# A change to a kernel

A Trainium2 kernel in raw Bass. Each change is traced through the code before it is run; then its result is given, and at the end why.

## The inputs

From the reference program:

~~~python
D_MODEL = 1024
BATCH = 1
SEQ = 512
DEPTH = 1
DEC_BATCH = 8
DEC_SEQ = 1
PAST_LEN = 2048
PAGE_SIZE = 128
H_A = 4
DK_A = 128
DV_A = 128
W_QK_A = H_A * DK_A
W_V_A = H_A * DV_A
C_CONV = 2 * W_QK_A + W_V_A
CONV_W = 4
CHUNK = 64
H_B = 8
HD_B = 64
W_B = H_B * HD_B
MOBA_BLOCK = 256
MOBA_TOPK = 3
Q_BLOCK = 64
ROPE_THETA = 500000.0
ROT_DIM = HD_B // 4
D_FF = 4 * D_MODEL
EPS = 1e-6
SPLIT_SIZES = (C_CONV, W_V_A, H_A, H_A, W_B, W_B, W_B, D_MODEL, D_MODEL)
N_IN = C_CONV + W_V_A + 2 * H_A + 3 * W_B + 2 * D_MODEL
F32 = jnp.float32
kernel_name = 'hybrid_gated_delta_moba_step'
_drawn_inputs = setup_inputs
def setup_inputs(seed: int = 0) -> dict:
    key = jax.random.key(seed)
    keys = jax.random.split(key, 20)
    n_pages = PAST_LEN // PAGE_SIZE
    n_pool = (DEC_BATCH * n_pages * 5) // 4
    def normal(k, shape, scale):
        return jax.random.normal(k, shape, F32) * scale
    def gain(k, shape):
        return 1.0 + normal(k, shape, 0.02)
    perm = jax.random.permutation(keys[4], n_pool)
    page_table = perm[:DEC_BATCH * n_pages].reshape(DEC_BATCH, n_pages).astype(jnp.int32)
    dt = jnp.exp(jax.random.uniform(keys[9], (DEPTH, H_A), F32, math.log(1e-3), math.log(1e-1)))
    return {
        'x_prompt': normal(keys[0], (BATCH, SEQ, D_MODEL), 1.0),
        'x_sample': normal(keys[1], (DEC_BATCH, DEC_SEQ, D_MODEL), 1.0),
        'cache_k': normal(keys[2], (DEPTH, n_pool, PAGE_SIZE, H_B, HD_B), 1.0),
        'cache_v': normal(keys[3], (DEPTH, n_pool, PAGE_SIZE, H_B, HD_B), 1.0),
        'page_table': page_table,
        'state_delta': normal(keys[5], (DEPTH, DEC_BATCH, H_A, DK_A, DV_A), 0.05),
        'state_conv': normal(keys[6], (DEPTH, DEC_BATCH, CONV_W - 1, C_CONV), 1.0),
        'norm1_w': gain(keys[7], (DEPTH, D_MODEL)),
        'w_in': normal(keys[8], (DEPTH, D_MODEL, N_IN), D_MODEL ** -0.5),
        'conv_w': normal(keys[10], (DEPTH, CONV_W, C_CONV), CONV_W ** -0.5),
        'a_log': jnp.log(jax.random.uniform(keys[11], (DEPTH, H_A), F32, 1.0, 16.0)),
        'dt_bias': dt + jnp.log(-jnp.expm1(-dt)),
        'delta_norm_w': gain(keys[12], (DEPTH, DV_A)),
        'w_proj_a': normal(keys[13], (DEPTH, W_V_A, D_MODEL), W_V_A ** -0.5),
        'w_proj_b': normal(keys[14], (DEPTH, W_B, D_MODEL), W_B ** -0.5),
        'w_out': normal(keys[15], (DEPTH, D_MODEL, D_MODEL), D_MODEL ** -0.5),
        'norm2_w': gain(keys[16], (DEPTH, D_MODEL)),
        'w_up': normal(keys[17], (DEPTH, D_MODEL, D_FF), D_MODEL ** -0.5),
        'w_down': normal(keys[18], (DEPTH, D_FF, D_MODEL), D_FF ** -0.5),
        'norm_f_w': gain(keys[19], (D_MODEL,)),
    }
def setup_inputs(seed=0):
    import zlib
    import numpy as np
    out = dict(_drawn_inputs(seed))
    spreads = {}
    factors = {'delta_norm_w': 65.478,
     'norm2_w': 9.353,
     'norm_f_w': 23.397,
     'cache_k': 4.447,
     'cache_v': 4.073}
    for name, (base, spread) in spreads.items():
        noise = np.random.default_rng([zlib.crc32(name.encode()), seed]).standard_normal(out[name].shape)
        drawn = base * np.exp(spread * noise) if base else spread * noise
        out[name] = jnp.asarray(drawn.astype(out[name].dtype))
    for name, factor in factors.items():
        out[name] = (out[name] * factor).astype(out[name].dtype)
    return out
~~~

## The kernel

This version passes the check below. Parts that the changes do not touch are left out, as marked.

~~~python
from contextlib import ExitStack
import numpy as np
import concourse.bass as bass
from concourse import mybir
ALU = mybir.AluOpType
ACT = mybir.ActivationFunctionType
AX = mybir.AxisListType
F32 = mybir.dt.float32
F32R = mybir.dt.float32r
I32 = mybir.dt.int32
U8 = mybir.dt.uint8
P = 128
DM = 1024
SEQ = 512
NS = 8
NT = SEQ + NS
KT = DM // P
PAST = 2048
PAGE = 128
NPAGE = PAST // PAGE
HA, DA = 4, 128
CC = 3 * HA * DA
CW = 4
HB, DB = 8, 64
# ... lines 25 to 30 left out
EPS = 1e-6
# ... lines 32 to 35 left out
NA = HB * SEQ // P
# ... lines 37 to 43 left out
U_GATE = N1
U_MERGE = U_GATE + 16
U_OUT = U_MERGE + 8
GATES_EARLY = 3
U_MLP = U_OUT + 8
NU = U_MLP + 64
# ... lines 50 to 55 stand in the diff
LAG = 4
TURN_AFTER = 3
VALUES = {"sums": 1, "decays": 1, "products": 1, "start": 1, "right": 1, "inverse_k": 1, "new_v": 1, "new_state": 1,
          "normalise": 1, "turn_out": 1}
def delta_order():
    slots = [[(stage, c) for c in range(p, NCH, 2) for stage in STAGES] for p in range(2)]
# ... lines 62 to 72 left out
R_N1, R_N2, R_CW, R_DN, R_N = 0, 8, 16, 64, 65
# ... lines 74 to 96 left out
class Link:
    def __init__(self, eng, sem):
        self.eng, self.sem, self.n = eng, sem, 0
    def __call__(self, ins):
        self.n = self.n + 1
        ins.then_inc(self.sem, 1)
        self.eng.wait_ge(self.sem, self.n)
def hybrid_step(nc, const_f, const_m, x_prompt, x_sample, cache_k, cache_v, page_table, state_delta, state_conv,
# ... lines 105 to 107 left out
    ht_dram = nc.dram_tensor("ht_dram", [P, KT, NT], F32, kind="Internal").ap()
    xp, xs = x_prompt[0], x_sample.rearrange("b s d -> (b s) d")
    ck = cache_k[0].rearrange("n l h d -> n l (h d)")
    cv = cache_v[0].rearrange("n l h d -> n l (h d)")
    with ExitStack() as ctx:
        pos = [16512]
        def at(name, shape, dt=F32, offset=None):
            size = int(np.prod(shape[1:])) * (1 if dt == U8 else 4)
            if offset is None:
                offset = pos[0]
                pos[0] += (size + 31) // 32 * 32
            return nc.alloc_sbuf_tensor_at(name, shape, dt, offset=offset)
# ... lines 120 to 123 left out
        w_high = at("w_high", [P, 2, KT, P], F32R)
        w_low = at("w_low", [P, 2, KT, P], F32R)
# ... lines 126 to 128 left out
        xh = at("xh", [P, KT, NT], F32R)
        xl = at("xl", [P, KT, NT], F32R)
        ht_at = pos[0]
        ht = at("ht", [P, KT, NT])
        gate_a = at("gate_a", [P, 8, NT], F32, ht_at)
        probt = at("probt", [P, 2, 512], F32, ht_at + 6 * NT * 4)
        cf = at("cf", [P, K_N])
        cm = at("cm", [P, 2, LEVELS, P], U8)
        fw = at("fw", [P, R_N])
# ... lines 138 to 140 left out
        ss = at("ss", [P, 8])
        rstd = at("rstd", [P, 8])
# ... lines 143 to 161 left out
        s1 = at("s1", [P, 64])
# ... lines 163 to 169 left out
        rb = at("rb", [P, NT])
# ... lines 171 to 184 left out
        junk = at("junk", [P, DM], F32, r2 + 16640)
        xn = at("xn", [P, 2, NT], F32, r2 + 16640 + 4096)
        r1 = pos[0]
        ring = at("ring", [P, 4, 2, WB], F32, r1)
        lg = at("lg", [P, NS, HB, NPAGE], F32, r1 + 16384)
        mtv = at("mtv", [P, 4, WB], F32, r1 + 20480)
        cmf = at("cmf", [P, 2, LEVELS, P], F32, r1 + 20480)
        vnew = at("vnew", [P, HA, DA], F32, r1 + 20480)
        st = at("st", [P, 2, HA, DA], F32, r1 + 22528)
        vb0 = at("vb0", [P, WB], F32, r1 + 26624)
# ... lines 195 to 200 stand in the diff
        mq = at("mq", [P, 2, NT], F32, r1 + 67712)
        pre = at("pre", [P, 2, 3 + SEQ], F32, r1 + 71872)
        cvr = at("cvr", [P, 2, SEQ], F32, r1 + 76000)
        scr = at("scr", [3 * NS, CC], F32, r1 + 71872)
        baf = at("baf", [8, NT], F32, r1 + 80128)
        qt = at("qt", [P, 4, SEQ], F32, r1 + 61568)
        kt = at("kt", [P, 4, SEQ], F32, r1 + 69760)
        prob = at("prob", [P, 2, 512], F32, r1 + 77952)
        d0 = r1 + 61568
# ... lines 210 to 224 left out
        sqh = at("sqh", [P, 2, NT], F32, r1 + 33280)
        ssum = at("ssum", [P, NT], F32, r1 + 37440)
        rel = at("rel", [P, 2, NT], F32, r1 + 39520)
        uu = at("uu", [P, 2, NT], F32, r1 + 43680)
        wf = at("wf", [P, DM], F32, r1 + 61568)
        yy = at("yy", [P, 2, DM], F32, r1 + 65664)
        assert r1 + 82208 <= 229376, r1 + 82208
        ps = ctx.enter_context(nc.psum_tensor("ps", [P, 8 * 512], F32))
        def bank(b, n=512, rows=P):
            return ps[0:rows, b * 512:b * 512 + n]
        def unit_ps(b):
            return ps[:, b * 1024 + 256:b * 1024 + 256 + NT]
        ident, ones = cf[:, K_ID:K_ID + P], cf[:, K_ONE:K_ONE + P]
        def sem(name):
            return ctx.enter_context(nc.semaphore(name))
# ... lines 240 to 255 stand in the diff
            qgt_out ktr_turned kt_out kk_sums an_ready qk_sums qkt_ready d_ready e_turned e_out lv_q0 lv_q1 lv_q_out0 lv_q_out1
            lv_e0 lv_e1 lv_e_out0 lv_e_out1 lv_d0 lv_d1 lv_d_out0 lv_d_out1 wt_sums wt_out vn_sums vn_new o_sums s_sums s_out osq_out on_ms on_root
            on_ready on_turned on_gated ona_h_out ona_l_out sm_t1 sm_outer sm_outer_out gate_out mix_ready
            mh_out ml_out h_out sq2_out ssum_ready hx_h hx_l rel_out relsq_out uu_ready uh_out ul_out yt_turned
# ... lines 260 to 271 stand in the diff
        once_at = {name: (engine, i) for engine, steps in once.items() for i, name in enumerate(steps)}
        once_done = dict.fromkeys(once, 0)
        def did(name):
            engine, i = once_at[name]
            assert once_done[engine] == i, name
            once_done[engine] += 1
            return once_sem[engine], 1
        def done(name):
            engine, i = once_at[name]
            return once_sem[engine], i + 1
        def w_source(u):
            def cut(w, row, col):
                return w[row:row + 512, col:col + P].rearrange("(k p) m -> p k m", p=P)
# ... lines 285 to 296 left out
        def load_unit(eng, u):
            if u >= 4:
                eng.wait_ge(S_lo, u - 3)
            for half, src in enumerate(w_source(u)):
                eng.dma_start(w_raw[:, u % 4, 4 * half:4 * half + 4, :], src).then_inc(w_landed[u % 4], 16)
        S_hi, S_lo = w_split_hi, w_split_lo
        def split_high(act, u, base=0):
            s = u % 4
            act.wait_ge(w_landed[s], 32 * (u // 4 + 1) + base * 8)
            if not isinstance(base, int) or base + u >= 2:
                act.wait_ge(unit_done, base + (u - 1))
            act.activation(w_high[:, u % 2], w_raw[:, s], ACT.Copy).then_inc(S_hi, 1)
        def split_low(dve, u, base=0):
            dve.wait_ge(S_hi, base + (u + 1))
            dve.tensor_tensor(w_low[:, u % 2], w_raw[:, u % 4], w_high[:, u % 2].bitcast(F32),
                              ALU.subtract).then_inc(S_lo, 1)
        def product(pe, u, out, rhs_h, rhs_l, ks=range(KT), before_k=None, first=0, whole=None):
            n, last = whole or len(ks), None
            for i, k in enumerate(ks):
                if before_k is not None:
                    before_k(i)
                for w, x in ((w_high, rhs_h), (w_high, rhs_l), (w_low, rhs_h)):
                    for a, b in ((0, 256), (256, NT)):
                        last = pe.matmul(out[:, a:b], w[:, u % 2, k, :], x[:, i, a:b],
                                         start=(first + i == 0 and w is w_high and x is rhs_h),
                                         stop=(first + i == n - 1 and w is w_low), skip_group_check=True)
# ... lines 323 to 328 stand in the diff
            return (GATES_EARLY - 1) * KT * (n + 1) // NA
        def low_done(i):
            return S["v_low_dve" if i % 2 else "v_low_pool"], i // 2 + 1
# ... lines 332 to 349 stand in the diff
            npool = cache_k.shape[1]
            def stream(cache, first, base, b=None):
                for r in range(8):
                    if b is not None:
                        taken, count = low_done(r + 4)
                        sp.wait_ge(taken, b * 4 + (count - 4))
                    elif r >= 4 or not first:
# ... lines 357 to 376 left out
            for u in range(U_GATE + 12, U_MLP):
                load_unit(sp, u)
                if u == U_GATE + 12:
                    sp.wait_ge(S["s_out"], NCH)
                    sp.dma_start(sd_prompt[0, 0].rearrange("h d e -> d h e"), st[:, NCH % 2]).then_inc(stored, 16)
                if u == U_MERGE + 4:
                    sp.wait_ge(S["sm_outer_out"], 8)
                    sp.dma_start(sd_sample[0].rearrange("b h d e -> d (b h) e"), state[:]).then_inc(stored, 16)
                if u >= U_OUT:
                    j = u - U_OUT
                    sp.wait_ge(S["mix_ready"], j + 1)
                    sp.dma_start(ht[:, j], ht_dram[:, j]).then_inc(ht_landed, 16)
# ... lines 389 to 399 left out
            sp.dma_start(wf[:], bc(norm_f_w.rearrange("(o n) -> o n", o=1), [P, DM])).then_inc(wf_landed, 16)
            for t in range(5):
                sp.wait_ge(S["y_out"], t + 1)
                if t < 4:
                    sp.dma_start(y_prompt[0, t * P:(t + 1) * P, :], yy[:, t % 2]).then_inc(stored, 16)
                else:
                    sp.dma_start(y_sample.rearrange("b s d -> (b s) d"), yy[0:NS, 0]).then_inc(stored, 16)
                if t < 3:
                    sp.wait_ge(stored, 16 * (4 + t))
            sp.wait_ge(stored, 16 * 8)
            sp.wait_ge(stored_kv, 16 * 4)
            sp.wait_ge(stored_cs, 16 * 2)
        @block.gpsimd
        def _(g):
            g.wait_ge(S["qb_out"], NS)
# ... lines 415 to 424 left out
            def values(n):
                for i in range(values_done[0], min(values_done[0] + n, GROUPS)):
                    if i % 2 == 0:
                        g.wait_ge(S["v_high_out"], i + 1)
                        g.tensor_tensor(v_low[:, i % 2], ring[:, i % 4].rearrange("p g c -> p (g c)"),
                                        v_high[:, i % 2].bitcast(F32), ALU.subtract).then_inc(S["v_low_pool"], 1)
                values_done[0] += n
            values(1)
            for stage, c in delta_order():
                values(VALUES.get(stage.rstrip("0123456789"), 0))
                if stage == "turn":
                    q, k, vv = (by_head(tm[:, c, i * 512:(i + 1) * 512]) for i in range(3))
                    if c == 0:
                        g.wait_ge(*done("gate_ready"))
# ... lines 439 to 445 left out
                    g.wait_ge(g_own, c + 1)
                    g.wait_ge(S["ktr_turned"], c + 1)
                    g.tensor_tensor(k, k, wide(ckb[:, c]), ALU.mult).then_inc(S["k_ready"], 1)
            values(GROUPS)
        @block.scalar
# ... lines 451 to 477 stand in the diff
                    act.wait_ge(*done("masks_out"))
                src = bank(4 + m % 2).rearrange("p (t c) -> p t c", t=4)
                dst = mtqk[:, :, m * P:(m + 1) * P] if m < 8 else mtv[:, :, (m - 8) * P:(m - 7) * P]
                A(dst, src, ACT.Copy).then_inc(S["mt_out"], 1)
            def conv_turned_out(j):
                act.wait_ge(S["tm_turned"], j + 1)
                A(tm[:, :, j * P:(j + 1) * P], bank(4 + j % 2).rearrange("p (t c) -> p t c", t=4), ACT.Copy)\
# ... lines 485 to 488 left out
            m_of = {u: (j if kind == "q" else 4 + j if kind == "k" else 8 + j)
                    for u, (kind, j, _) in enumerate(UNITS1) if kind in "qkv"}
            for u, (kind, j, _) in enumerate(UNITS1):
                if u + 5 < U_GATE + 4:
                    load_unit(act, u + 5)
                split_high(act, u + 2)
                act.wait_ge(unit_done, u + 1)
                if kind in "qkv":
# ... lines 497 to 503 stand in the diff
                        act.wait_ge(S["vn_out"], j + 1)
                elif kind == "ba":
                    A(baf[:], unit_ps(u % 2)[0:8, :], ACT.Copy).then_inc(unit_out, 1)
                elif kind == "c":
                    if j == 0:
                        act.wait_ge(*done("scr_out"))
                        act.wait_ge(*done("pre_zero"))
                    if j >= 2:
                        act.wait_ge(S["conv_out"], j - 1)
                    link(A(pre[:, j % 2, 3:3 + SEQ], unit_ps(u % 2)[:, 0:SEQ], ACT.Copy))
                    A(tail[:, j], unit_ps(u % 2)[:, SEQ - 3:NT], ACT.Copy).then_inc(unit_out, 1)
# ... lines 515 to 518 left out
                else:
                    A(zs[:, j], unit_ps(u % 2), ACT.Silu).then_inc(unit_out, 1)
                    if j == 0:
                        silu(11)
                        conv_turned_out(10)
                    if j == 1:
                        conv_turned_out(11)
                if u in (5, 6):
                    for b in range(4 * (u - 5), 4 * (u - 5) + 4):
                        act.wait_ge(S["qb_sums"], b + 1)
# ... lines 529 to 534 stand in the diff
                        .then_inc(stored_kv, 16)
                    act.dma_start(k_sample[0].rearrange("b s h d -> (b s) (h d)"), mts[:, WB:2 * WB])\
                        .then_inc(stored_kv, 16)
                if u == 14:
                    A(beta[:], ba[:, :, 0:HA], ACT.Sigmoid).then_inc(*did("sig_out"))
                    link(A(alog[:], alog[:], ACT.Exp))
                    act.wait_ge(*done("sp_in"))
                    link(A(gt[:], gt[:], ACT.Exp, scale=-1.0))
                    A(gt[:], gt[:], ACT.Ln, bias=1.0).then_inc(*did("sp_out"))
                if u == 15:
                    act.wait_ge(S["mt_out"], 12)
                    act.wait_ge(S["mts_out"], 12)
                    act.dma_start(v_prompt[0, 0].rearrange("(t p) h d -> p t (h d)", p=P), mtv[:])\
                        .then_inc(stored_kv, 16)
                    act.dma_start(v_sample[0].rearrange("b s h d -> (b s) (h d)"), mts[:, 2 * WB:])\
                        .then_inc(stored_kv, 16)
            def gate(n):
# ... lines 552 to 554 left out
                act.wait_ge(unit_done, u + 1)
                if n not in (6, 7):
                    split_high(act, u + 2)
                if n == 0:
                    act.wait_ge(ht_kept, 16)
                A((gate_a if n < 8 else gate_b)[:, n % 8], gate_ps(n), ACT.Sigmoid).then_inc(S["gate_out"], 1)
            act.wait_ge(stored_kv, 64)
            act.wait_ge(*done("own_out"))
            for n in range(8):
                act.wait_ge(S["qk_turned"], n + 1)
                if n == 0:
                    act.wait_ge(S["conv_out"], 12)
                    act.wait_ge(*done("ba_out"))
# ... lines 568 to 571 left out
            def turned_probs(n):
# ... lines 573 to 576 left out
                A(probt[:, n % 2, 0:M], bank(2 + n % 2, M), ACT.Copy).then_inc(S["pt_out"], 1)
            def attention_high(c):
                act.wait_ge(S["att_pv"], HB * (c + 1))
                A(onb_h[:, :, c * P:(c + 1) * P], bank(4).rearrange("p (t c) -> p t c", t=4),
                  ACT.Copy).then_inc(S["onb_h_out"], 1)
            for n in range(NA):
# ... lines 583 to 587 left out
                A(prob[:, n % 2, 0:N], score_bank(n, N), ACT.Exp, bias=nbias[:, n % 3:n % 3 + 1],
                  accum_out=rs[:, n:n + 1]).then_inc(S["att_exp"], 1)
# ... lines 590 to 600 left out
            act.wait_ge(*done("tail_turned"))
# ... lines 602 to 699 left out
            A(s1[:], cvs[:, 0:8, :].rearrange("p t b -> p (t b)"), ACT.Square).then_inc(*did("sm_silu"))
            gate(8)
            act.wait_ge(*done("sm_ms"))
            A(s1[:], s1[:], ACT.Sqrt).then_inc(*did("sm_root"))
            A(s5[0:NS, 0:HA], gg[0:NS, 4, :], ACT.Exp).then_inc(*did("sm_bdin"))
# ... lines 705 to 708 left out
            A(knt[:], bank(5, DA, 32), ACT.Copy).then_inc(*did("sm_t1o"))
# ... lines 710 to 712 left out
            A(s1[:, 0:32], bank(4, 32), ACT.Square).then_inc(*did("sm_osq"))
            gate(14)
            act.wait_ge(*done("sm_oms"))
            A(s2[:, 0:32], s2[:, 0:32], ACT.Sqrt).then_inc(*did("sm_oroot"))
            act.wait_ge(*done("sm_on"))
            A(ona_h[:, :, SEQ:NT], s3[:, 0:32].rearrange("p (h b) -> p h b", h=HA), ACT.Copy).then_inc(*did("sm_oh"))
            act.wait_ge(*done("os_ready"))
            A(onb_h[:, :, SEQ:NT], s4[:, 0:32].rearrange("p (c b) -> p c b", c=4), ACT.Copy).then_inc(*did("os_h"))
            gate(15)
            for j in range(8):
                split_high(act, U_MERGE + j + 2)
                act.wait_ge(S["mix_ready"], j + 1)
                A(mh[:, j], mx_[:], ACT.Copy).then_inc(S["mh_out"], 1)
            for j in range(8):
# ... lines 727 to 730 left out
                A(sqh[:, j % 2], ht[:, j], ACT.Square).then_inc(S["sq2_out"], 1)
                A(xh[:, j], ht[:, j], ACT.Copy, scale=fw[:, R_N2 + j:R_N2 + j + 1]).then_inc(S["hx_h"], 1)
            def mlp(g, last=False):
                for i in range(16):
                    if 1 <= i <= 8:
                        act.wait_ge(S["uu_ready"], g * 8 + i)
                        A(mh[:, i - 1], uu[:, (i - 1) % 2], ACT.Copy).then_inc(S["uh_out"], 1)
                    if not (last and i >= 14):
                        split_high(act, U_MLP + i + 2, g * 16)
                    if i < 8:
                        act.wait_ge(unit_done, g * 16 + (U_MLP + i + 1))
                        A(rel[:, i % 2], unit_ps((U_MLP + i) % 2), ACT.Relu).then_inc(S["rel_out"], 1)
                        act.wait_ge(S["rel_out"], g * 8 + (i + 1))
                        A(rel[:, i % 2], rel[:, i % 2], ACT.Square).then_inc(S["relsq_out"], 1)
# ... lines 745 to 747 left out
            for t in range(5):
                n = P if t < 4 else NS
                act.wait_ge(S["yt_turned"], t + 1)
                A(rel[:].rearrange("p a n -> p (a n)")[0:n, 0:DM], ps[0:n, (t % 4) * 1024:(t % 4) * 1024 + DM],
                  ACT.Square, accum_out=ss[0:n, t:t + 1]).then_inc(S["y_sq"], 1)
                act.wait_ge(S["y_ms"], t + 1)
                A(rstd[0:n, t:t + 1], ss[0:n, t:t + 1], ACT.Sqrt).then_inc(S["y_root"], 1)
        @block.vector
        def _(v):
# ... lines 757 to 798 stand in the diff
            def reduce_keys(n0, n):
                for i in range(n0, n0 + n):
                    b, r = divmod(i, 8)
                    v.wait_ge(S["k_prod"], i + 1)
                    v.tensor_reduce(lg[:, b, :, 2 * r:2 * r + 2].rearrange("p h g -> p g h"),
                                    ring[:, i % 4].rearrange("p g (h d) -> p g h d", d=DB), AX.X, ALU.add)\
                        .then_inc(S["k_red"], 1)
            rope = cf[:, K_ROPE:].rearrange("p (t c) -> p t c", t=5)
# ... lines 807 to 820 left out
            def conv(j):
                u = 13 + j
                v.wait_ge(unit_out, u + 1)
# ... lines 824 to 830 left out
                STT(c, x[:, 3:3 + SEQ], w[3], c, ALU.mult, ALU.add).then_inc(S["conv_out"], 1)
            n_red = 0
            for u, (kind, j, _) in enumerate(UNITS1):
# ... lines 834 to 836 left out
                if u > 0 and UNITS1[u - 1][0] in "qkv":
                    m = (u - 1) - (1 if u - 1 > 4 else 0)
                    v.wait_ge(S["mq_turned"], m + 1)
                    v.tensor_copy(mts[:, m * P:(m + 1) * P], bank(6, P, NS)).then_inc(S["mts_out"], 1)
                if u == 4:
                    v.wait_ge(S["mts_out"], 4)
                    sample_rotate(0).then_inc(*did("rope_q"))
                if u == 5:
                    v.wait_ge(*done("ba_turned"))
                    link(v.tensor_copy(ba[:, 0:4, :], bank(7, 32).rearrange("p (t c) -> p t c", t=4)))
                    v.tensor_copy(ba[0:NS, 4, :], bank(7, 40, NS)[:, 32:40]).then_inc(*did("ba_out"))
                if u == 10:
                    v.wait_ge(S["mts_out"], 8)
                    v.wait_ge(*done("rope_q"))
                    sample_rotate(WB).then_inc(S["rope_k"], 1)
                    v.wait_ge(S["mt_out"], 8)
                    x = mtqk[:].rearrange("p t (h d) -> p t h d", d=DB)
                    tmp = [cvr[:, 0].rearrange("p (t c) -> p t c", t=4), cvr[:, 1].rearrange("p (t c) -> p t c", t=4)]
                    for half in range(2):
# ... lines 856 to 861 left out
                        if half:
                            ins.then_inc(S["rope_k"], 1)
# ... lines 864 to 1188 left out
            for j in range(8):
# ... lines 1190 to 1197 left out
                TT(mx_[:], sga[:], sgb[:], ALU.add).then_inc(S["mix_ready"], 1)
# ... lines 1199 to 1201 left out
                TT(ml[:, j], mx_[:], mh[:, j].bitcast(F32), ALU.subtract).then_inc(S["ml_out"], 1)
                v.wait_ge(S["ml_out"], j + 1)
            for j in range(8):
                v.wait_ge(unit_done, U_OUT + j + 1)
                v.wait_ge(ht_landed, 16 * (j + 1))
                TT(ht[:, j], unit_ps((U_OUT + j) % 2), ht[:, j], ALU.add).then_inc(S["h_out"], 1)
                split_low(v, U_OUT + j + 2)
                v.wait_ge(S["sq2_out"], j + 1)
                if j == 0:
                    v.wait_ge(stored, 48)
                    v.tensor_copy(ssum[:], sqh[:, 0]).then_inc(S["ssum_ready"], 1)
                else:
                    v.wait_ge(S["ssum_ready"], j)
                    TT(ssum[:], ssum[:], sqh[:, j % 2], ALU.add).then_inc(S["ssum_ready"], 1)
# ... lines 1216 to 1220 left out
            v.reciprocal(rb[:], rb[:]).then_inc(*did("inv_ready"))
            v.wait_ge(*done("inv_ready"))
            def mlp(g, last=False):
                for i in range(16):
# ... lines 1225 to 1228 left out
                    if i >= 8:
                        j = i - 8
                        v.wait_ge(unit_done, g * 16 + (U_MLP + i + 1))
                        TT(ht[:, j], unit_ps((U_MLP + i) % 2), ht[:, j], ALU.add).then_inc(S["h_out"], 1)
                    if not (last and i >= 14):
                        split_low(v, U_MLP + i + 2, g * 16)
                    if i < 8:
                        v.wait_ge(S["relsq_out"], g * 8 + (i + 1))
                        TT(uu[:, i % 2], rel[:, i % 2], rb[:], ALU.mult).then_inc(S["uu_ready"], 1)
# ... lines 1238 to 1241 left out
            v.wait_ge(wf_landed, 16)
            for t in range(5):
                n = P if t < 4 else NS
                v.wait_ge(S["y_sq"], t + 1)
                TS(ss[0:n, t:t + 1], ss[0:n, t:t + 1], 1.0 / DM, EPS, ALU.mult, ALU.add).then_inc(S["y_ms"], 1)
                v.wait_ge(S["y_root"], t + 1)
                link(v.reciprocal(rstd[0:n, t:t + 1], rstd[0:n, t:t + 1]))
                if t >= 2:
                    v.wait_ge(stored, 16 * (2 + t))
                STT(yy[0:n, t % 2], ps[0:n, (t % 4) * 1024:(t % 4) * 1024 + DM], rstd[0:n, t:t + 1], wf[0:n, :],
                    ALU.mult, ALU.mult).then_inc(S["y_out"], 1)
        @block.tensor
        def _(pe):
            mm, tr = pe.matmul, pe.transpose
            def turn4(dst_bank, srcs, n=P):
                for i, s in enumerate(srcs):
# ... lines 1258 to 1285 stand in the diff
                if m >= 2:
# ... lines 1287 to 1293 stand in the diff
                turn4(4 + m % 2, [mq[:, m % 2, t * P:(t + 1) * P] for t in range(4)])
                tr(bank(6, P, NS), mq[:, m % 2, SEQ:NT], ident).then_inc(S["mq_turned"], 1)
            def turn_conv(j):
                pe.wait_ge(S["silu_out"], j + 1)
                if j >= 2:
                    pe.wait_ge(S["tm_out"], j - 1)
                else:
                    pe.wait_ge(S["mt_out"], 12)
                turn4(4 + j % 2, [cvr[:, j % 2, t * P:(t + 1) * P] for t in range(4)]).then_inc(S["tm_turned"], 1)
            for u, (kind, j, _) in enumerate(UNITS1):
                pe.wait_ge(S_lo, u + 1)
# ... lines 1305 to 1312 stand in the diff
                if u == 5:
                    pe.wait_ge(unit_out, 5)
                    for t in range(5):
                        n = P if t < 4 else NS
                        last = tr(bank(7)[0:n, 8 * t:8 * t + 8], baf[:, t * P:t * P + n], cf[0:8, K_ID:K_ID + 8])
                    last.then_inc(*did("ba_turned"))
                    pe.wait_ge(*done("rope_q"))
                if u in (5, 6):
                    for b in range(4 * (u - 5), 4 * (u - 5) + 4):
                        if b == 0:
                            pe.wait_ge(S["mt_out"], 4)
                            pe.wait_ge(S["mts_out"], 4)
                        if b == 3:
                            pe.wait_ge(*done("ba_out"))
                        if b >= 4:
                            pe.wait_ge(S["qb_out"], b - 3)
                        mm(bank(4 + b % 4), bc(cf[0:NS, K_ID + b:K_ID + b + 1], [NS, P]), mts[:, 0:WB],
                           start=True, stop=True).then_inc(S["qb_sums"], 1)
# ... lines 1331 to 1336 left out
            def gate(n, first=0, last=KT):
# ... lines 1338 to 1346 left out
                if last == KT:
                    end.then_inc(unit_done, 1)
            pe.wait_ge(unit_out, N1)
            pe.wait_ge(S["rope_k"], 2)
# ... lines 1351 to 1374 left out
            def pv_prompt(n):
# ... lines 1376 to 1382 left out
                for t in range(q_t + 1):
                    last = mm(bank(4)[rows, (h // 2) * P:(h // 2 + 1) * P], mtv[:, t, h * DB:(h + 1) * DB],
                              probt[:, n % 2, t * P:(t + 1) * P], start=(t == 0), stop=(t == q_t),
                              skip_group_check=True)
# ... lines 1387 to 1428 left out
            mm(bank(6, 128)[:, 64:128], cf[0:NS, K_ONE:K_ONE + P], s2[0:NS, :], start=True, stop=True,
               skip_group_check=True).then_inc(*did("den_sums"))
# ... lines 1431 to 1444 left out
            def values(n):
                for g in range(values_done[0], min(values_done[0] + n, GROUPS)):
# ... lines 1447 to 1453 left out
                    for i in range(2):
                        first = (b * NPAGE + 2 * r + i) * 2 * HB
# ... lines 1456 to 1470 left out
            for stage, c in delta_order():
# ... lines 1472 to 1474 left out
                def part(i):
# ... lines 1476 to 1554 left out
            for b in range(NS):
                for h in range(HA):
                    n = b * HA + h
                    last = mm(bank(7)[:, n:n + 1], state[:, n], s6[:, n:n + 1], start=True, stop=True,
                              skip_group_check=True)
# ... lines 1560 to 1574 left out
            for b in range(NS):
                for h in range(HA):
                    n = b * HA + h
                    last = mm(bank(4)[:, n:n + 1], state[:, n], cvs[:, h, b:b + 1], start=True, stop=True,
                              skip_group_check=True)
# ... lines 1580 to 1595 left out
            for j in range(8):
# ... lines 1597 to 1602 left out
                product(pe, u, unit_ps(u % 2), mh, ml,
                        before_k=(lambda k: pe.wait_ge(S["ml_out"], k + 1)) if j == 0 else None).then_inc(unit_done, 1)
# ... lines 1605 to 1626 left out
            for t in range(5):
# ... lines 1628 to 1630 left out
                for k in range(KT):
                    col = (t % 4) * 1024 + k * P
# ... lines 1633 to 1639 left out
def kernel(**inputs):
# ... lines 1641 to 1643 left out
    const_f, const_m = constants()
# ... lines 1645 to 1655 left out
~~~

## The check

Each version is built for the chip and then run in the instruction-level simulator with its race detector on. The run must end, and the outputs must be finite and agree with the reference within bounds. A version can fail by a data race, a semaphore race, a deadlock, NaN or inf, wrong values, a read of memory that it has not written, or a refusal by the build. The simulator fills memory that was never written with NaN and refuses most reads of bytes that still belong to an earlier tile.

## Change 1, to the kernel above

~~~diff
--- before.py
+++ after.py
@@ -50,6 +50,8 @@
 K_ID, K_ONE, K_TRI, K_CAUS, K_STRICT, K_INCT, K_LT8, K_ROPE = 0, 128, 256, 384, 512, 640, 768, 832
 K_N = K_ROPE + 5 * ROT
 LEVELS = 7
+TILES = (4, 0, 1, 2, 3)
+SPLIT_ORDER = (0, 4, 1, 5, 2, 6, 3, 7)
 STAGES = (["sums", "decays", "turn", "products", "start"]
           + [f"{part}{lv}" for lv in range(1, LEVELS) for part in ("left", "right")]
           + ["inverse_k", "new_v", "new_state", "normalise", "turn_out", "keep_out"])
@@ -195,6 +197,7 @@
         tm = at("tm", [P, NCH, CC], F32, r1 + 28672)
         xin = at("xin", [P, 5, DM], F32, r1 + 28672)
         wr = at("wr", [R_N, P], F32, r1 + 28672 + 20480)
+        yn = at("yn", [P, 5, DM], F32, r1 + 28672 + 20480 + 512)
         state = at("state", [P, NS * HA, DA], F32, r1 + 36864)
         zs = at("zs", [P, 4, NT], F32, r1 + 53248)
         mts = at("mts", [NS, 3 * WB], F32, r1 + 61568)
@@ -240,16 +243,16 @@
         def bc(ap, shape):
             return ap.broadcast_to(shape)
         (c_landed, x_landed0, x_landed1, x_landed2, x_landed3, x_landed4, pt_landed, st_landed, stored, stored_kv,
-         stored_cs, wf_landed, ht_kept, ht_landed, id_landed) = [sem(n) for n in (
+         stored_cs, wf_landed, ht_kept, ht_landed, id_landed, wr_landed) = [sem(n) for n in (
             "c_landed", "x_landed0", "x_landed1", "x_landed2", "x_landed3", "x_landed4", "pt_landed", "st_landed",
-            "stored", "stored_kv", "stored_cs", "wf_landed", "ht_kept", "ht_landed", "id_landed")]
+            "stored", "stored_kv", "stored_cs", "wf_landed", "ht_kept", "ht_landed", "id_landed", "wr_landed")]
         x_landed = [x_landed0, x_landed1, x_landed2, x_landed3, x_landed4]
         w_landed = [sem(f"w_landed{i}") for i in range(4)]
         kv_landed = [sem(f"kv_landed{i}") for i in range(4)]
         a_own, v_own, g_own = sem("a_own"), sem("v_own"), sem("g_own")
         w_split_hi, w_split_lo, unit_done = sem("w_split_hi"), sem("w_split_lo"), sem("unit_done")
         unit_out = sem("unit_out")
-        names = """x_squares ms_ready xt_turned ht_out xn_ready xh_out xl_out mq_turned mt_out mts_out vn_out qb_sums qb_out rope_k
+        names = """x_squares y_ready y_turned ht_turned ht_out xn_ready xh_out xl_out mq_turned mt_out mts_out vn_out qb_sums qb_out rope_k
             k_prod k_red conv_out silu_out tm_turned tm_out qk_turned qk_out att_sums att_max att_exp pt_turned
             pt_out att_pv onb_h_out onb_l_out sel_turned pv_done sq_out sq_red gu_ready gb_sums
             dec_in dec_n dec_t gl_in gl_out q_scaled qg_scaled k_scaled k_ready q_turned qt_out qg_turned
@@ -260,12 +263,12 @@
             y_sq y_ms y_root y_out v_scaled vb_masked vb_turned vb_out diag_out v_high_out v_low_pool v_low_dve""".split()
         S = {n: sem(n) for n in names}
         once = {
-            "vector": """rstd_ready fw_out scr_out masks_out pre_zero rope_q ba_out own_out sp_in gate_ready sel_red bias_ready
+            "vector": """fw_out scr_out masks_out pre_zero rope_q ba_out own_out sp_in gate_ready sel_red bias_ready
                 lg_biased row_sums den_out gc_out ssr_in wz_low row_head sm_conv sm_ms sm_bd sm_decay sm_dlt sm_bdo
                 sm_oms sm_on os_ready os_l inv_ready""".split(),
-            "scalar": """root_ready rb_out sig_out sp_out tail_out lg_exp own_exp egc_out ssr_out wz_high wz_end sm_silu sm_root sm_bdin
+            "scalar": """sig_out sp_out tail_out lg_exp own_exp egc_out ssr_out wz_high wz_end sm_silu sm_root sm_bdin
                 sm_t1o sm_osq sm_oroot sm_oh os_h""".split(),
-            "tensor": """fw_turned rb_sums scr_turned ba_turned tail_turned sel2_turned bias_sums den_sums gc_sums sm_sums
+            "tensor": """fw_turned scr_turned ba_turned tail_turned sel2_turned bias_sums den_sums gc_sums sm_sums
                 sm_bsums sm_kv sm_o sm_osum ss_sums""".split(),
         }
         once_sem = {engine: sem(f"{engine}_steps") for engine in once}
@@ -323,6 +326,12 @@
             return last
         def score_bank(n, cols=512):
             return bank((0, 1, 5)[n % 3], cols)
+        def turned_half(k, half):
+            return ps[:, 2048 * (1 - half):2048 * (2 - half)].rearrange("p (t k c) -> p t k c", t=2, k=KT)[:, :, k]
+        def token_half(ap, half):
+            return ap[:, 256 * half:256 * half + 256].rearrange("p (t c) -> p t c", t=2)
+        def mix_ps(u):
+            return unit_ps(u % 2 if u else 3)
         def gate_ps(n):
             return unit_ps(3 if n < GATES_EARLY else (U_GATE + n) % 2)
         def gate_share(n):
@@ -332,18 +341,19 @@
         block = ctx.enter_context(nc.Block())
         @block.sync
         def _(sp):
-            sp.dma_start(cf[:], const_f).then_inc(id_landed, 16)
+            sp.dma_start(cf[:, 0:P], const_f[:, 0:P]).then_inc(id_landed, 16)
+            sp.dma_start(xin[0:NS, 4, :], xs).then_inc(x_landed[4], 16)
             for t in range(4):
                 sp.dma_start(xin[:, t, :], xp[t * P:(t + 1) * P, :]).then_inc(x_landed[t], 16)
-            sp.dma_start(xin[0:NS, 4, :], xs).then_inc(x_landed[4], 16)
-            sp.dma_start(wr[R_N1:R_N1 + 8, :], norm1_w[0].rearrange("(t p) -> t p", p=P)).then_inc(c_landed, 16)
-            sp.dma_start(wr[R_N2:R_N2 + 8, :], norm2_w[0].rearrange("(t p) -> t p", p=P)).then_inc(c_landed, 16)
-            sp.dma_start(wr[R_CW:R_CW + 48, :], conv_w[0].rearrange("i (t p) -> (i t) p", p=P)).then_inc(c_landed, 16)
-            sp.dma_start(wr[R_DN:R_DN + 1, :], delta_norm_w).then_inc(c_landed, 16)
+            load_unit(sp, 0)
+            load_unit(sp, 1)
+            sp.dma_start(cf[:, P:], const_f[:, P:]).then_inc(c_landed, 16)
             sp.dma_start(cmf[:], const_m.rearrange("p (a l c) -> p a l c", a=2, l=LEVELS)).then_inc(c_landed, 16)
             sp.dma_start(alog[:], bc(a_log, [P, HA])).then_inc(c_landed, 16)
             sp.dma_start(dtb[:], bc(dt_bias, [P, HA])).then_inc(c_landed, 16)
             sp.dma_start(scr[:], state_conv[0].rearrange("b i c -> (b i) c")).then_inc(c_landed, 16)
+            load_unit(sp, 2)
+            load_unit(sp, 3)
             sp.dma_start(pt[:], page_table.rearrange("b n -> (b n)").rearrange("(o n) -> o n", o=1)).then_inc(pt_landed, 16)
             sp.dma_start(sc_sample[0, :, 0:2, :], state_conv[0, :, 1:3, :]).then_inc(stored, 16)
             sp.wait_ge(pt_landed, 16)
@@ -451,27 +461,35 @@
         def _(act):
             A = act.activation
             link = Link(act, a_own)
-            for t in range(5):
+            act.dma_start(wr[R_N1:R_N1 + 8, :], norm1_w[0].rearrange("(t p) -> t p", p=P)).then_inc(wr_landed, 16)
+            act.dma_start(wr[R_N2:R_N2 + 8, :], norm2_w[0].rearrange("(t p) -> t p", p=P)).then_inc(wr_landed, 16)
+            act.dma_start(wr[R_CW:R_CW + 48, :], conv_w[0].rearrange("i (t p) -> (i t) p", p=P)).then_inc(wr_landed, 16)
+            act.dma_start(wr[R_DN:R_DN + 1, :], delta_norm_w).then_inc(wr_landed, 16)
+            for i, t in enumerate(TILES):
                 n = P if t < 4 else NS
                 act.wait_ge(x_landed[t], 16)
-                if t == 0:
-                    act.wait_ge(S["ms_ready"], 1)
-                A(junk[0:n, :], xin[0:n, t, :], ACT.Square, accum_out=ss[0:n, t:t + 1]).then_inc(S["x_squares"], 1)
-                act.wait_ge(S["x_squares"], t + 1)
-                if t < 4:
-                    load_unit(act, t)
-            act.wait_ge(S["ms_ready"], 2)
-            A(rstd[:], ss[:], ACT.Sqrt).then_inc(*did("root_ready"))
-            act.wait_ge(*done("rb_sums"))
-            A(rb[:], unit_ps(3), ACT.Copy).then_inc(*did("rb_out"))
-            for k in range(KT):
-                act.wait_ge(S["xn_ready"], k + 1)
-                A(xh[:, k], xn[:, k % 2], ACT.Copy).then_inc(S["xh_out"], 1)
-                if k in (1, 2):
-                    split_high(act, k - 1)
+                if i > 0:
+                    act.wait_ge(S["x_squares"], i)
+                A(junk[0:n, :], xin[0:n, t, :], ACT.Square, scale=DM ** -0.5, accum_out=ss[0:n, t:t + 1])\
+                    .then_inc(S["x_squares"], 1)
+            act.wait_ge(S["xn_ready"], 1)
+            A(xh[:, :, SEQ:NT], xn[:, 0, 0:KT * NS].rearrange("p (k b) -> p k b", k=KT), ACT.Copy)\
+                .then_inc(S["xh_out"], 1)
+            split_high(act, 0)
+            for half in range(2):
+                act.wait_ge(S["y_turned"], 3 + 2 * half)
+                for i, k in enumerate(SPLIT_ORDER):
+                    act.wait_ge(S["xl_out"], KT * half + max(i, 1))
+                    A(token_half(xh[:, k], half), turned_half(k, half), ACT.Copy,
+                      scale=fw[:, R_N1 + k:R_N1 + k + 1]).then_inc(S["xh_out"], 1)
+            split_high(act, 1)
             load_unit(act, 4)
-            act.wait_ge(S["ht_out"], KT)
-            act.dma_start(ht_dram, ht[:]).then_inc(ht_kept, 16)
+            def kept_raw(i):
+                t, part = divmod(i, 2)
+                n = P if t < 4 else NS
+                act.wait_ge(S["ht_turned"], i + 1)
+                A(ht[:, 4 * part:4 * part + 4, t * P:t * P + n],
+                  bank(7).rearrange("p (k c) -> p k c", k=4)[:, :, 0:n], ACT.Copy).then_inc(S["ht_out"], 1)
             def turned_out(m):
                 act.wait_ge(S["mq_turned"], m + 1)
                 if m == 8:
@@ -497,7 +515,7 @@
                     m = m_of[u]
                     if m >= 2:
                         act.wait_ge(S["mq_turned"], m - 1)
-                    A(mq[:, m % 2], unit_ps(u % 2), ACT.Copy).then_inc(unit_out, 1)
+                    A(mq[:, m % 2], mix_ps(u), ACT.Copy).then_inc(unit_out, 1)
                     if kind == "v":
                         act.wait_ge(unit_out, u + 1)
                         A(vnew_s[:, j], mq[:, m % 2, SEQ:NT], ACT.Copy).then_inc(S["vn_out"], 1)
@@ -529,6 +547,12 @@
                         A(qb[:, b], bank(4 + b % 4), ACT.Copy).then_inc(S["qb_out"], 1)
                 if u - 1 in m_of:
                     turned_out(m_of[u - 1])
+                if u < 5:
+                    kept_raw(2 * u)
+                    kept_raw(2 * u + 1)
+                if u == 4:
+                    act.wait_ge(S["ht_out"], 10)
+                    act.dma_start(ht_dram, ht[:]).then_inc(ht_kept, 16)
                 if u == 11:
                     act.wait_ge(S["rope_k"], 2)
                     act.dma_start(k_prompt[0, 0].rearrange("(t p) h d -> p t (h d)", p=P), mtqk[:, :, WB:])\
@@ -757,42 +781,40 @@
             link = Link(v, v_own)
             TT, TS, STT = v.tensor_tensor, v.tensor_scalar, v.scalar_tensor_tensor
             link(v.memset(ba[:], 0.0))
-            v.memset(ss[:], 1.0).then_inc(S["ms_ready"], 1)
-            for k in range(KT):
-                v.wait_ge(S["xt_turned"], k + 1)
-                v.tensor_copy(ht[:, k], unit_ps(k % 3)).then_inc(S["ht_out"], 1)
-            v.wait_ge(S["ms_ready"], 1)
-            v.wait_ge(S["x_squares"], 5)
-            TS(ss[:], ss[:], 1.0 / DM, EPS, ALU.mult, ALU.add).then_inc(S["ms_ready"], 1)
-            v.wait_ge(*done("root_ready"))
-            v.reciprocal(rstd[:], rstd[:]).then_inc(*did("rstd_ready"))
-            v.wait_ge(*done("fw_turned"))
-            v.tensor_copy(fw[:], ps[:, 1024:1024 + R_N]).then_inc(*did("fw_out"))
-            v.wait_ge(*done("fw_out"))
-            v.wait_ge(*done("rb_out"))
-            for k in range(KT + 1):
-                if k < KT:
-                    v.wait_ge(S["ht_out"], k + 1)
-                    if k >= 2:
-                        v.wait_ge(S["xl_out"], k - 1)
-                        v.wait_ge(S["xh_out"], k - 1)
-                    STT(xn[:, k % 2], ht[:, k], fw[:, R_N1 + k:R_N1 + k + 1], rb[:], ALU.mult, ALU.mult)\
+            for i, t in enumerate(TILES):
+                n = P if t < 4 else NS
+                v.wait_ge(S["x_squares"], i + 1)
+                link(TS(rstd[0:n, t:t + 1], ss[0:n, t:t + 1], EPS, -0.5, ALU.add, ALU.mult))
+                TS(yn[0:n, t, :], xin[0:n, t, :], rstd[0:n, t:t + 1], None, ALU.mult).then_inc(S["y_ready"], 1)
+                if i == 1:
+                    v.wait_ge(*done("fw_turned"))
+                    v.tensor_copy(fw[:], ps[:, 1024:1024 + R_N]).then_inc(*did("fw_out"))
+                    v.wait_ge(*done("fw_out"))
+                    v.wait_ge(S["y_turned"], 1)
+                    TT(xn[:, 0, 0:KT * NS].rearrange("p (k b) -> p k b", k=KT),
+                       ps[:, 0:KT * NS].rearrange("p (k b) -> p k b", k=KT),
+                       bc(fw[:, R_N1:R_N1 + KT].rearrange("p (k o) -> p k o", o=1), [P, KT, NS]), ALU.mult)\
                         .then_inc(S["xn_ready"], 1)
-                if k > 0:
-                    v.wait_ge(S["xh_out"], k)
-                    TT(xl[:, k - 1], xn[:, (k - 1) % 2], xh[:, k - 1].bitcast(F32), ALU.subtract)\
-                        .then_inc(S["xl_out"], 1)
-                if k in (3, 4):
-                    split_low(v, k - 3)
+            v.wait_ge(S["xn_ready"], 1)
+            v.wait_ge(S["xh_out"], 1)
+            TT(xl[:, :, SEQ:NT], xn[:, 0, 0:KT * NS].rearrange("p (k b) -> p k b", k=KT),
+               xh[:, :, SEQ:NT].bitcast(F32), ALU.subtract).then_inc(S["xl_out"], 1)
+            split_low(v, 0)
+            for half in range(2):
+                for i, k in enumerate(SPLIT_ORDER):
+                    v.wait_ge(S["xh_out"], KT * half + i + 2)
+                    STT(token_half(xl[:, k], half), turned_half(k, half), fw[:, R_N1 + k:R_N1 + k + 1],
+                        token_half(xh[:, k], half).bitcast(F32), ALU.mult, ALU.subtract).then_inc(S["xl_out"], 1)
+            split_low(v, 1)
             v.wait_ge(*done("scr_turned"))
             for i in range(3):
                 ins = v.tensor_copy(xp4[:, :, :, i],
-                                    bank(6, 12 * 24).rearrange("p (t b i) -> p t b i", t=12, i=3)[:, :, :, i])
+                                    bank(5, 12 * 24).rearrange("p (t b i) -> p t b i", t=12, i=3)[:, :, :, i])
                 if i == 2:
                     ins.then_inc(*did("scr_out"))
                 else:
                     link(ins)
-            v.wait_ge(c_landed, 16 * 8)
+            v.wait_ge(c_landed, 16 * 5)
             v.tensor_copy(cm[:], cmf[:]).then_inc(*did("masks_out"))
             v.wait_ge(*done("scr_out"))
             v.memset(pre[:, :, 0:3], 0.0).then_inc(*did("pre_zero"))
@@ -1258,28 +1280,46 @@
                     last = tr(bank(dst_bank)[:, i * P:(i + 1) * P], s, ident)
                 return last
             pe.wait_ge(id_landed, 16)
-            for t in range(5):
-                pe.wait_ge(x_landed[t], 16)
-            for k in range(KT):
-                if k >= 3:
-                    pe.wait_ge(S["ht_out"], k - 2)
-                for t in range(5):
-                    n = P if t < 4 else NS
-                    last = tr(unit_ps(k % 3)[:, t * P:t * P + n], xin[0:n, t, k * P:(k + 1) * P], cf[0:n, K_ID:K_ID + n])
-                last.then_inc(S["xt_turned"], 1)
-            pe.wait_ge(S["ht_out"], KT)
-            pe.wait_ge(c_landed, 16 * 8)
-            tr(ps[:, 1024:1024 + R_N], wr[:], cf[0:R_N, K_ID:K_ID + R_N]).then_inc(*did("fw_turned"))
-            pe.wait_ge(*done("rstd_ready"))
-            for t in range(5):
+            for i, t in enumerate(TILES):
                 n = P if t < 4 else NS
-                last = mm(unit_ps(3)[:, t * P:t * P + n], bc(rstd[0:n, t:t + 1], [n, P]),
-                          cf[0:n, K_ID:K_ID + n], start=True, stop=True, skip_group_check=True)
-            last.then_inc(*did("rb_sums"))
-            pe.wait_ge(*done("rb_out"))
-            for t in range(12):
-                last = tr(bank(6)[:, t * 24:(t + 1) * 24], scr[:, t * P:(t + 1) * P], cf[0:24, K_ID:K_ID + 24])
-            last.then_inc(*did("scr_turned"))
+                pe.wait_ge(S["y_ready"], i + 1)
+                if t == 2:
+                    pe.wait_ge(S["xn_ready"], 1)
+                if t == 3:
+                    pe.wait_ge(*done("fw_out"))
+                for k in range(KT):
+                    col = NS * k if t == 4 else 1024 * ((t + 2) % 4) + k * P
+                    last = tr(ps[:, col:col + n], yn[0:n, t, k * P:(k + 1) * P], cf[0:n, K_ID:K_ID + n])
+                last.then_inc(S["y_turned"], 1)
+                if t == 4:
+                    pe.wait_ge(wr_landed, 16 * 4)
+                    tr(ps[:, 1024:1024 + R_N], wr[:], cf[0:R_N, K_ID:K_ID + R_N]).then_inc(*did("fw_turned"))
+            def turn_raw(i):
+                t, part = divmod(i, 2)
+                n = P if t < 4 else NS
+                if i:
+                    pe.wait_ge(S["ht_out"], i)
+                else:
+                    pe.wait_ge(unit_out, 1)
+                for k in range(4):
+                    last = tr(bank(7)[:, k * P:k * P + n], xin[0:n, t, (4 * part + k) * P:(4 * part + k + 1) * P],
+                              cf[0:n, K_ID:K_ID + n])
+                last.then_inc(S["ht_turned"], 1)
+            def first_unit():
+                pe.wait_ge(S["xl_out"], 1 + KT)
+                for half, (a, b) in enumerate(((0, 256), (256, NT))):
+                    for i, k in enumerate(SPLIT_ORDER):
+                        if half:
+                            pe.wait_ge(S["xl_out"], 1 + KT + i + 1)
+                        for w, x in ((w_high, xh), (w_high, xl), (w_low, xh)):
+                            last = mm(mix_ps(0)[:, a:b], w[:, 0, k, :], x[:, k, a:b],
+                                      start=(i == 0 and w is w_high and x is xh),
+                                      stop=(i == KT - 1 and w is w_low), skip_group_check=True)
+                last.then_inc(unit_done, 1)
+                pe.wait_ge(c_landed, 16 * 5)
+                for t in range(12):
+                    last = tr(bank(5)[:, t * 24:(t + 1) * 24], scr[:, t * P:(t + 1) * P], cf[0:24, K_ID:K_ID + 24])
+                last.then_inc(*did("scr_turned"))
             def turn_moba(m):
                 u = m if m < 4 else m + 1
                 pe.wait_ge(unit_out, u + 1)
@@ -1287,7 +1327,7 @@
                     pe.wait_ge(S["mt_out"], m - 1)
                 if m >= 1:
                     pe.wait_ge(S["mts_out"], m)
-                if m == 0:
+                if m == 1:
                     pe.wait_ge(*done("scr_out"))
                 if m == 4:
                     pe.wait_ge(S["qb_out"], NS)
@@ -1305,8 +1345,10 @@
                 if u >= 2:
                     pe.wait_ge(unit_out, u - 1)
                 if u == 0:
-                    pe.wait_ge(S["ht_out"], KT)
-                    product(pe, u, unit_ps(u % 2), xh, xl, before_k=lambda k: pe.wait_ge(S["xl_out"], k + 1))\
+                    first_unit()
+                elif u <= 5:
+                    product(pe, u, unit_ps(u % 2), xh, xl,
+                            before_k=lambda k: turn_raw(2 * u - 2 + k // 4) if k in (2, 6) else None)\
                         .then_inc(unit_done, 1)
                 else:
                     product(pe, u, unit_ps(u % 2), xh, xl).then_inc(unit_done, 1)
~~~

### Trace

1. The hunks, in order.
 - Constants: adds `TILES` and `SPLIT_ORDER`.
 - SBUF: adds `yn` at r1+49664, 20480 bytes.
 - Semaphores: adds `wr_landed`, `y_ready`, `y_turned` and `ht_turned`; drops `ms_ready`, `xt_turned`, `root_ready`, `rb_out`, `rstd_ready` and `rb_sums`.
 - Helpers: adds `turned_half`, `token_half` and `mix_ps`.
 - Sync: splits `cf`, loads the sample rows first, and issues units 0 to 3.
 - Scalar: loads `wr`, squares with scale DM**-0.5, writes `xh` from PSUM, and adds `kept_raw`. Unit 0 is read through `mix_ps`.
 - Vector: makes `rstd` with one TS, then `yn`, `fw`, the sample xn and `xl`. It reads scr from bank 5 and waits c_landed 80.
 - Tensor: turns `yn`, and adds `turn_raw` in bank 7 and `first_unit`. `turn_moba` now waits scr_out at m == 1.

2. Space. `yn` ends at r1+49664+20480 = r1+70144, below `pre` and `scr` at r1+71872. `wr` ends at r1+49664, so it touches `yn` without overlap. `yn` lies over `zs` (53248), `mts` (61568) and the front of `mq` (67712). The first write of `mq` waits `unit_done` 1, and the tensor queue issues that after every `yn` transpose. `mts` comes later than that and `zs` later still. `xin` keeps its bytes for `turn_raw`. The overlap is closed.

3. Load counts. `wr_landed` gets 4 DMAs, and the wait is 16*4. `c_landed` gets cf rest, cmf, alog, dtb and scr, which is 5, and the waits are 16*5. The identity columns 0:128 come under `id_landed`. `w_landed[0]` gets 32 from unit 0 before unit 4, since `load_unit(act, 4)` waits `S_lo` 1. Counts agree.

4. Can the opening chain deadlock? Scalar squares tile 4, giving x_squares 1. Vector then makes rstd and `yn`, giving y_ready 1. Tensor turns tile 4 into columns 0..63, giving y_turned 1, then `wr` into bank 2, giving fw_turned. Vector at i = 1 copies `fw`, waits y_turned 1 and raises xn_ready. Scalar's squares never wait on vector, so x_squares reaches 5. Tensor at t == 2 waits xn_ready and at t == 3 waits fw_out, and vector supplies both at i = 1. No cycle forms.

5. PSUM placement. t=0 has (0+2)%4 = 2, so banks 4 and 5. t=1 takes 6 and 7, t=2 takes 0 and 1, t=3 takes 2 and 3. `turned_half(k, 0)` takes columns 2048..4095, tokens 0..255, and half 1 takes 0..2047. The waits y_turned 3 and 5 match. `fw` was copied from bank 2 before t=3 overwrites it, and the sample rows of bank 0 were read before t=2.

6. Do scalar and vector meet in one bank? Scalar step i waits xl_out >= max(i, 1). At i = 2 vector step 0 is done, and step 1 (k=4, banks 5 and 7) may run beside k=1 (banks 4 and 6). At i = 7, step 6 (k=3, banks 4 and 6) runs beside k=7 (banks 5 and 7). In half 1 with i = 0 the wait is 8, so step 7 of half 0 (banks 5, 7) runs beside banks 0 and 2. Vector step i waits xh_out 8*half+i+2, which is scalar's own step i plus the sample copy. The alternating order keeps the banks apart. Counts end at 17 on both sides.

7. `first_unit`: `mix_ps(0)` is `unit_ps(3)`, columns 3328..3847, in banks 6 and 7. It waits xl_out 9, so all half-0 reads of banks 4 to 7 are over. Half 1 waits 9+i+1, up to 17. The start flag falls on i = 0 of each half, in separate banks (0:256 in bank 6, 256:520 in bank 7), so sums stay whole. scr goes to bank 5, free by then. Unit 1 writes banks 2 and 3 and waits S_lo 2, raised after all half-1 reads. Closed.

8. `turn_raw`/`kept_raw`: i = 0 waits unit_out 1, which follows the read of banks 6 and 7. Unit 1 does i = 0, 1; unit 3 does 4, 5; unit 5 does 8, 9. Each waits ht_out i, and `kept_raw(2u)` at scalar's u waits on the product of u+1. That product needs S_lo u+2, and its `split_high(act, u + 2)` (for u=0, unit 2) is already issued or not needed. ht_out ends at 10 before the DMA of `ht`. No cycle.

9. Is bank 7 free at u == 5? After the unit 5 product, the tensor engine waits unit_out 5 and writes columns 0..39 of bank 7 from `baf`. `kept_raw(9)` reads columns 0..7 of that bank after the baf copy that gives unit_out 5, and the printed lines have no tensor wait for ht_out 10. Twelve matmuls stand between the last `turn_raw` and the baf transposes, while the read covers 32 columns, so in time the read normally ends first. This is a possible race that rests on timing.

10. Values. What does `link(TS(rstd[0:n, t:t + 1], ss[0:n, t:t + 1], EPS, -0.5, ALU.add, ALU.mult))` compute? `ss` holds sum(x²)/1024 because the Square has scale DM**-0.5, so ss is about 1. The result is (ss + 1e-6) * -0.5, about -0.5. The old path took Sqrt and then `reciprocal`, giving about +1. Both of those were removed and no inverse root stands anywhere on the new path.

11. Consequence. `yn` = -0.5 x rather than x/rms, with the wrong sign and half the size. The copies to `xh` and `xl` multiply only by `fw`, so nothing restores the factor. `v_prompt` is written from `mtv`, a linear product, and comes out near -0.5 times the reference. k_prompt is the same after rotation. The sigmoid, softplus and later normalisations stay finite for such inputs, so no NaN source appears.

12. Weighing. The -0.5 multiplication is certain on every schedule, and it reaches outputs linearly. The unordered bank 7 read of step 9 is the rival, but it needs the scalar read to lag twelve matmuls or a detector that judges by ordering alone. The forecast is a run that ends with finite, wrong values.

Verdict before the run: it gives wrong values (chance of passing: 2 in 100).

### Result

The version failed with a data race.

~~~text
PsumBankConflict: PSUM bank conflict (core 0): Activation READ(ps) and the earlier PE WRITE(ps) both use PSUM bank 7, partitions 0-31, and nothing orders them: the earlier instruction is PE instruction #406 and engine Activation is only synchronized with PE instructions through #389.
Prior Instruction I-5741 :  PE Matmult out=[dt.float32@ps_set+3616:[[4096, 8], [1, 8]]] in=[dt.float32@cf_62_set:[[912, 8], [1, 8]], dt.float32@baf_131_set+512:[[520, 8], [1, 8]]] start_tensor_calc=True stop_tensor_calc=True is_transpose=True tile_size=(32, 32) tile_position=(0, 0)  update:S[tensor_steps]++1
Current Instruction I-2017 : ACT Activation wait:S[ht_turned]>=10 out=[dt.float32@ht_59_set+2592:[[4160, 128], [520, 4], [1, 8]]] in=[dt.float32@ps_set+3584:[[4096, 128], [128, 4], [1, 8]], 0, 1, 0] func=ActivationFunctionType.Copy  update:S[ht_out]++1
~~~

## Trying a fix

Step 9 found it: PE #406 is the last `baf` transpose, #389 the last `turn_raw` transpose, and `kept_raw(9)` is the unordered bank 7 read. The tensor queue must wait `ht_out` 10. Step 10's missing inverse root was hidden behind it and needs Sqrt and `reciprocal` per tile.

~~~diff
--- before.py
+++ after.py
@@ -264,8 +264,8 @@
         S = {n: sem(n) for n in names}
         once = {
-            "vector": """fw_out scr_out masks_out pre_zero rope_q ba_out own_out sp_in gate_ready sel_red bias_ready
+            "vector": """ms0 ms1 fw_out ms2 ms3 ms4 scr_out masks_out pre_zero rope_q ba_out own_out sp_in gate_ready sel_red bias_ready
                 lg_biased row_sums den_out gc_out ssr_in wz_low row_head sm_conv sm_ms sm_bd sm_decay sm_dlt sm_bdo
                 sm_oms sm_on os_ready os_l inv_ready""".split(),
-            "scalar": """sig_out sp_out tail_out lg_exp own_exp egc_out ssr_out wz_high wz_end sm_silu sm_root sm_bdin
+            "scalar": """root0 root1 root2 root3 root4 sig_out sp_out tail_out lg_exp own_exp egc_out ssr_out wz_high wz_end sm_silu sm_root sm_bdin
                 sm_t1o sm_osq sm_oroot sm_oh os_h""".split(),
             "tensor": """fw_turned scr_turned ba_turned tail_turned sel2_turned bias_sums den_sums gc_sums sm_sums
@@ -473,4 +473,6 @@
                 A(junk[0:n, :], xin[0:n, t, :], ACT.Square, scale=DM ** -0.5, accum_out=ss[0:n, t:t + 1])\
                     .then_inc(S["x_squares"], 1)
+                act.wait_ge(*done(f"ms{i}"))
+                A(rstd[0:n, t:t + 1], rstd[0:n, t:t + 1], ACT.Sqrt).then_inc(*did(f"root{i}"))
             act.wait_ge(S["xn_ready"], 1)
             A(xh[:, :, SEQ:NT], xn[:, 0, 0:KT * NS].rearrange("p (k b) -> p k b", k=KT), ACT.Copy)\
@@ -785,5 +787,7 @@
                 n = P if t < 4 else NS
                 v.wait_ge(S["x_squares"], i + 1)
-                link(TS(rstd[0:n, t:t + 1], ss[0:n, t:t + 1], EPS, -0.5, ALU.add, ALU.mult))
+                TS(rstd[0:n, t:t + 1], ss[0:n, t:t + 1], EPS, None, ALU.add).then_inc(*did(f"ms{i}"))
+                v.wait_ge(*done(f"root{i}"))
+                link(v.reciprocal(rstd[0:n, t:t + 1], rstd[0:n, t:t + 1]))
                 TS(yn[0:n, t, :], xin[0:n, t, :], rstd[0:n, t:t + 1], None, ALU.mult).then_inc(S["y_ready"], 1)
                 if i == 1:
@@ -1355,4 +1359,5 @@
                 if u == 5:
                     pe.wait_ge(unit_out, 5)
+                    pe.wait_ge(S["ht_out"], 10)
                     for t in range(5):
                         n = P if t < 4 else NS
~~~

`kept_raw(9)` needs PE only through #389, so the new wait before the `baf` transposes orders the read without a cycle. Each tile now gets mean plus EPS, Sqrt, then `reciprocal`, so `yn` is x over its root mean square. Steps `ms2` to `ms4` follow `fw_out`, matching the step order, and scalar and vector alternate forward only. The remaining risk is a third fault, later in the left-out parts, that the early stop hid. Chance of passing: 83 in 100.

The patched version passed the check.

The run confirms that the two repairs pass together; it was not run on a chip. No run tested either hunk alone, so the `rstd` repair is unproven by itself. The wait on `ht_out` 10 cures the race, since `kept_raw(9)` must finish before the `baf` transposes. It makes the tensor queue wait for scalar there. The Sqrt steps make scalar wait for vector's `ms{i}` step before it squares the next tile.

## Why change 1 failed

The rule, from the message: two engines may not use one PSUM bank and quadrant unless something orders them. Before the change bank 7 had no `kept_raw` reads, and `rb_out` covered the copy of `unit_ps(3)`.

The Trainium skill's PSUM page says a TensorE write and a ScalarE read there at once raise `PSUM_COLLISION` and give wrong data. Whether they would overlap on a chip depends on a delay longer than the 12 matmuls; not run.

The trace in hindsight. Step 9 reached the exact pair and its missing wait. It then discounted the pair with "in time the read normally ends first" and "a possible race that rests on timing". Step 12 therefore put step 10 above it.

The stated check runs with a race detector, so a missing order counts whatever the gap. Recounting which `ht_out` values the tensor engine waits for (at most 9) before the `baf` transposes showed a missing order on every schedule. Step 9 also placed the read in columns 0..7 while counting 32 columns; the read takes four groups of 8, starting at 0, 128, 256 and 384.

Steps 10 and 11 stand by arithmetic: `EPS, -0.5, ALU.add, ALU.mult` gives about -0.5. The first run stopped at the race, and the patched version mends both, so no run showed that outcome at the outputs.

Step 6 misread one wait: in half 1 with i = 0, `KT * half + max(i, 1)` is 9, not 8, so step 7 of half 0 is already done and does not run beside it. The true order is stricter, so the step's conclusion stands.

Step 2 asserted that "`xin` keeps its bytes" without comparing `tm` at r1+28672 or `state` at r1+36864, each of which overlaps both `xin` and `yn`. The first write of `tm` waits `tm_turned` 1, whose transposes wait `mt_out` 12 and so come after the last `turn_raw`. The lines that load `state` are not printed, so that overlap rests on the passing run.

Step 8 named the wrong split. The product of unit u+1 needs the split of unit u+1, while `split_high(act, u + 2)` at scalar's u serves the unit after it. The needed one was issued earlier, so the step's conclusion of no cycle stands.

To carry over. When a change moves PSUM evacuations beside later users of the same bank, match the last read's completion count against the waits of the next writer. Treat a missing order as a certain failure under a race detector, however many instructions lie between.
